# A change to a kernel

A Trainium2 kernel in raw Bass. Each change is traced through the code before it is run; then its result is given, and at the end why.

## The inputs

From the reference program:

~~~python
D_MODEL = 1024
BATCH = 1
SEQ = 256
DEPTH = 2
N_MEM = 256
N_MIXERS = 2
D_MIX = D_MODEL
ML_HEADS = 4
ML_HEAD_DIM = 192
ML_WIDTH = ML_HEADS * ML_HEAD_DIM
ML_CHUNK = 64
RG_WIDTH = 768
RG_BLOCKS = 8
RG_BLOCK_DIM = RG_WIDTH // RG_BLOCKS
RG_CONV = 4
RG_C = 8.0
XA_HEADS = 4
XA_HEAD_DIM = 64
XA_WIDTH = XA_HEADS * XA_HEAD_DIM
PEER_HEADS = 8
PEER_KEYS = 128
PEER_EXPERTS = PEER_KEYS * PEER_KEYS
PEER_HALF = 128
PEER_QDIM = 2 * PEER_HALF
PEER_TOPK = 16
PEER_TOK_BLOCK = 128
DN_ALPHA = (2 * DEPTH) ** 0.25
DN_BETA = (8 * DEPTH) ** -0.25
LN_EPS = 1e-5
N_A = (DEPTH + 1) // 2
N_B = DEPTH // 2
ML_IN = 4 * ML_WIDTH + 2 * ML_HEADS + XA_WIDTH
RG_IN = 2 * RG_WIDTH + XA_WIDTH
N_MIXERS_2 = 4
D_FF = 2816
EPS = 1e-6
S5_GROUP = 16
S5_GROUPS = D_MODEL // S5_GROUP
S5_STATE = 64
DT_MIN = 1e-3
DT_MAX = 1e-1
CONV_W = 31
GM_CHUNK = 128
GM_E = 2 * D_MODEL
GM_HEADS = 8
HEAD_DIM = 64
AT_HEADS = D_MODEL // HEAD_DIM
PATTERNS = ((128, 1), (512, 4), (2048, 16))
BLOCK = 128
def setup_inputs(seed=0):
    out = dict(first_inputs(seed))
    for name, value in second_inputs(seed + 1).items():
        if name != "x":
            out[name + "_2"] = value
    return out
def setup_inputs(seed=0):
    import zlib
    import numpy as np
    out = dict(_drawn_inputs(seed))
    spreads = {}
    factors = {'mlstm_norm_g': 8.0,
     'rglru_conv_b': 5.814,
     'rglru_b_a': 43.955,
     'rglru_b_x': 24.697,
     'peer_w_q': 5.595,
     'peer_subkeys': 5.583,
     'peer_u': 6.181,
     'peer_v': 5.592,
     's5_a_re_2': 200.0,
     's5_b_glu_2': 8.0,
     'cv_b_in_2': 8.0,
     'cv_dw_b_2': 5.117,
     'cv_ln_b_2': 8.0,
     'cv_b_out_2': 6.207,
     's5_a_im_2': 26.712,
     's5_log_dt_2': 28.576,
     's5_b_re_2': 37.168,
     's5_b_im_2': 36.848,
     's5_c_re_2': 37.264,
     's5_c_im_2': 37.32}
    for name, (base, spread) in spreads.items():
        noise = np.random.default_rng([zlib.crc32(name.encode()), seed]).standard_normal(out[name].shape)
        drawn = base * np.exp(spread * noise) if base else spread * noise
        out[name] = __import__('jax').numpy.asarray(drawn.astype(out[name].dtype))
    for name, factor in factors.items():
        out[name] = (out[name] * factor).astype(out[name].dtype)
    return out
~~~

## The kernel

This version passes the check below. Parts that the changes do not touch are left out, as marked.

~~~python
from contextlib import ExitStack
import numpy as np
import concourse.bass as bass
from concourse import mybir
ACT = mybir.ActivationFunctionType
ALU = mybir.AluOpType
AX = mybir.AxisListType.X
F32 = mybir.dt.float32
F32R = mybir.dt.float32r
U32 = mybir.dt.uint32
P = 128
S = 256
TT = S // P
D = 1024
KD = D // P
DEPTH = 2
ALPHA = (2 * DEPTH) ** 0.25
# ... lines 18 to 27 left out
PR_HEADS, PR_K = 8, 16
PR_KEYS = 128
FF = 2816
FF_T = FF // P
S5_J = 32
# ... lines 33 to 36 left out
BANKS = 4
HI_SLOTS = 6
U_SLOTS = V_SLOTS = 8
# ... lines 40 to 42 left out
        self.who, self.found, self.n = who, found, 0
    def step(self, label=None):
        self.n += 1
        if label is not None:
            self.found[label] = (self.who, self.n)
        return 1
def weight_plan(A):
# ... lines 50 to 52 left out
    def rows(name, w, r0, k, p=P):
# ... lines 54 to 65 left out
    def ffn(l, s):
# ... lines 67 to 69 left out
        for c in range(FF_T // 2):
            rows(f"w2.{l}{s}.{c}", A["ffn_w2_2"][l, s // 2], 256 * c, 2)
# ... lines 72 to 84 left out
    plan.append(("r.a", A["rglru_w_a"][0].rearrange("g i j -> i g j"), RG_D, RG_B, RG_D))
    plan.append(("r.i", A["rglru_w_x"][0].rearrange("g i j -> i g j"), RG_D, RG_B, RG_D))
# ... lines 87 to 91 left out
    for l in range(DEPTH):
        ffn(l, 0)
        if l == 0:
# ... lines 95 to 98 left out
            for c in range(4):
                rows(f"s.out{c}", A["s5_w_out_2"][0], 256 * c, 2)
        else:
            for c in range(4):
                columns(f"c.a{c}", A["cv_w_in_2"][0], 256 * c, 256)
                columns(f"c.g{c}", A["cv_w_in_2"][0], D + 256 * c, 256)
            for c in range(4):
                rows(f"c.out{c}", A["cv_w_out_2"][0], 256 * c, 2)
        ffn(l, 2)
    return plan
def slots_of(names, slots, start, fixed=()):
    at, last, fills = start, {}, {}
    place = {}
    for name in names:
        if (name[:3] == "w1." or name in ("s.in0", "c.a0")) and at % 2:
            at += 1
        for first, slot in fixed:
            while name == first and at % slots != slot:
                at += 1
        n = at % slots
        fills[n] = fills.get(n, 0) + 1
        place[name] = (n, fills[n], last.get(n))
        last[n] = name
        at += 1
    return place
def row_plan(A):
    g = [("mnorm", A["mlstm_norm_g"][0])]
    for i in range(DEPTH):
        g += [(f"ln1g{i}", A["ln1_g"][i]), (f"ln1b{i}", A["ln1_b"][i]), (f"ln2g{i}", A["ln2_g"][i]), (f"ln2b{i}", A["ln2_b"][i])]
    for l in range(DEPTH):
# ... lines 129 to 134 left out
COL_PRE, COL_D, COL_GLU, COL_BIN, COL_DWB, COL_LNG, COL_LNB = 0, 48, 56, 64, 80, 88, 96
COL_ROWS = 104
RG_CB, RG_BA, RG_BX, RG_LAM = 32, 40, 48, 56
def build(nc, A, out, known):
    found = {}
# ... lines 140 to 146 left out
    with ctx:
        base = {}
        def sb(name, shape, dt=F32):
            base[name] = -(-nc.sbuf_base // 32) * 32
            return ctx.enter_context(nc.sbuf_tensor(name, shape, dt))
        def over(name, which, at, *shape):
            return nc.alloc_sbuf_tensor_at(name, [P, *shape], F32R, offset=base[which] + 4 * at)
        names = (["pe_steps", "act_steps", "dve_steps", "pool_steps", "params", "tokens", "memory", "stored"]
                 + [f"weights{i}" for i in range(RING)] + [f"rows{i}" for i in range(ROWS)]
                 + [f"u_rows{i}" for i in range(U_SLOTS)] + [f"v_rows{i}" for i in range(V_SLOTS)]
                 + ["s5_b", "s5_c"])
        sems = {n: ctx.enter_context(nc.semaphore(n)) for n in names}
        pe_steps, act_steps, dve_steps, pool_steps, params, tokens, memory, stored, s5_b, s5_c = (
            sems[n] for n in ("pe_steps", "act_steps", "dve_steps", "pool_steps", "params", "tokens", "memory", "stored", "s5_b", "s5_c"))
        def by(label):
            who, n = known[label] if known is not None else ("pe_steps", 1)
            return sems[who], n
        def count_of(label):
            return by(label)[1]
        def landed(name, label):
            n = found.get(("count", name), 0) + 16
# ... lines 168 to 171 left out
        x_tok = sb("x_tok", [P, TT, D])
        x_fm = sb("x_fm", [P, KD, S])
        mix_fm = sb("mix_fm", [P, RG_B + 2, S])
        rowb = sb("rowb", [P, ROWS, D])
        k_mem = sb("k_mem", [P, DEPTH, 2, S])
        v_mem = sb("v_mem", [P, DEPTH, TT, XA_W])
# ... lines 178 to 182 left out
        skT = sb("skT", [P, 2 * DEPTH, PR_KEYS])
        mask32 = sb("mask32", [P, 32])
        iota16 = sb("iota16", [P, PR_K])
        stat = sb("stat", [P, 64])
        arena = sb("arena", [P, ARENA])
        ps = ctx.enter_context(nc.psum_tensor("ps", [P, BANKS, 512], F32))
        acc = ctx.enter_context(nc.psum_tensor("acc", [P, 2 * TT, 512], F32))
        def area(at, *shape):
            n = int(np.prod(shape))
            assert at + n <= ARENA, (at, shape)
            v = arena[:, at:at + n]
            if len(shape) == 2:
                v = v.rearrange("p (a b) -> p a b", b=shape[1])
            elif len(shape) == 3:
                v = v.rearrange("p (a b c) -> p a b c", b=shape[1], c=shape[2])
            elif len(shape) == 4:
                v = v.rearrange("p (a b c d) -> p a b c d", b=shape[1], c=shape[2], d=shape[3])
            return v
        def x_tile(t, k):
            return x_tok[:, t, 128 * k:128 * k + 128]
        block = ctx.enter_context(nc.Block())
        TE = Steps("pe_steps", found)
        AC = Steps("act_steps", found)
        VE = Steps("dve_steps", found)
# ... lines 207 to 209 left out
        tiles, tile_bank = [], {}
        def open_tile(name):
            i = len(tiles)
            if i >= BANKS:
                pe.wait_ge(*by("read " + tiles[i - BANKS]))
            tiles.append(name)
            tile_bank[name] = i % BANKS
            return ps[:, i % BANKS, :]
        def tile_of(e, name):
            engine_of[e.who].wait_ge(pe_steps, count_of("tile " + name))
            return ps[:, tile_bank[name], :]
        def chunk(name, e=None):
            _, _, p, k, n = chunks[chunk_at[name]]
            slot, fill, _ = ring_at[name]
            if e is not None:
                engine_of[e.who].wait_ge(sems[f"weights{slot}"], 16 * fill)
            return ring[0:p, slot, 0:k * n].rearrange("p (k n) -> p k n", k=k)
        def mm(o, l, r, first, last):
            return pe.matmul(o, l, r, start=first, stop=last)
# ... lines 229 to 235 left out
        def act_split(name):
            slot, fill, _ = ring_at[name]
            last = hi_at[name][2]
            if last is not None:
                act.wait_ge(pe_steps, count_of("used " + last))
            act.wait_ge(sems[f"weights{slot}"], 16 * fill)
            act.copy(parts(name)[0], flat(name, ring, slot)).then_inc(act_steps, AC.step("hi " + name))
        def dve_split(name):
            slot, fill, _ = ring_at[name]
            hi, lo = parts(name)
            dve.wait_ge(act_steps, count_of("hi " + name))
            dve.wait_ge(sems[f"weights{slot}"], 16 * fill)
            dve.tensor_tensor(lo, flat(name, ring, slot), hi.bitcast(F32), ALU.subtract).then_inc(dve_steps, VE.step("lo " + name))
# ... lines 249 to 258 left out
        def mm3(o, left, right, first, last):
            mm(o, left[0], right[0], first, False)
            mm(o, left[0], right[1], False, False)
            return mm(o, left[1], right[0], False, last)
        def row(name, e):
            i = rows_at[name]
            engine_of[e.who].wait_ge(sems[f"rows{i % ROWS}"], 16 * (i // ROWS + 1))
# ... lines 266 to 288 left out
        def release(name):
            found[f"used {name}"] = (TE.who, TE.n)
# ... lines 291 to 367 left out
        def act_attention_exps(i, p_of, heads):
            for h in heads:
                act.wait_ge(dve_steps, count_of(f"xmax{i}.{h}"))
                o = tile_of(AC, f"xs{i}.{h}")
                for t in range(TT):
                    act.activation(p_of(h)[:, t, :], o[:, 256 * t:256 * t + 256], ACT.Exp,
                                           bias=stat[:, 2 * h + t:2 * h + t + 1], scale=XA_DH ** -0.5,
# ... lines 375 to 381 left out
        def act_attention_out(i, m0):
            for pair in range(2):
                o = tile_of(AC, f"xo{i}.{pair}")
                act.copy(mix_fm[:, m0 + pair, :], o[:, 0:256]).then_inc(act_steps, AC.step(f"read xo{i}.{pair}"))
            found[f"xa{i} ready"] = (AC.who, AC.n)
# ... lines 387 to 392 stand in the diff
            for h in range(2):
                dve.bn_stats(ln_bn[:, t, h, :], x_tok[:, t, 512 * h:512 * h + 512]).then_inc(dve_steps, VE.step())
        def dve_ln_centred(t, g):
            dve.scalar_tensor_tensor(x_tok[:, t, :], x_tok[:, t, :], ln_ag[:, t, 0:1], row(g, VE), ALU.subtract, ALU.mult).then_inc(
                dve_steps, VE.step(f"row {g}"))
        def dve_ln_scaled(t, b, label):
            dve.scalar_tensor_tensor(x_tok[:, t, :], x_tok[:, t, :], ln_std[:, t:t + 1], row(b, VE), ALU.mult, ALU.add).then_inc(
                dve_steps, VE.step(label))
        def dve_mix_ln(i, t):
            g, b = f"ln1g{i}", f"ln1b{i}"
            dve.wait_ge(pe_steps, count_of(f"acc mix{i}.{t}"))
            dve_ln_sum(t)
# ... lines 405 to 414 left out
            dve.wait_ge(dve_steps, VE.n)
            dve_ln_scaled(t, b, f"x xp{i}.{t}")
            dve.wait_ge(dve_steps, VE.n)
            found[f"row {b}"] = (VE.who, VE.n)
# ... lines 419 to 426 stand in the diff
                dve_ln_stats(t)
                dve.wait_ge(dve_steps, VE.n)
                dve.bn_aggr(ln_ag[:, t, :], ln_bn[:, t, :, :].rearrange("p a b -> p (a b)")).then_inc(dve_steps, VE.step())
                dve.wait_ge(dve_steps, VE.n)
# ... lines 431 to 433 left out
            else:
# ... lines 435 to 441 left out
                found[f"x {('xrt', 'ffn00')[i]}.{t}"] = (VE.who, VE.n)
# ... lines 443 to 446 left out
        def x_transposed(name, e, out_of, scale=None, func=None):
            for c in range(KD // 2):
                who = (AC, VE)[c % 2]
                if who is not e:
                    continue
                o = tile_of(e, f"{name}.{c}")
                if scale is None:
                    dst = out_of[:, 2 * c:2 * c + 2, :].rearrange("p a b -> p (a b)")
                    ins = act.copy(dst, o) if e is AC else dve.tensor_copy(dst, o)
                    ins.then_inc(sems[e.who], e.step(f"read {name}.{c}"))
                else:
                    for k in range(2):
                        dst, sc = out_of[:, 2 * c + k, :], scale[:, 2 * c + k:2 * c + k + 1]
                        if e is AC:
                            ins = act.activation(dst, o[:, 256 * k:256 * k + 256], ACT.Copy, scale=sc)
                        else:
                            ins = dve.tensor_scalar(dst, o[:, 256 * k:256 * k + 256], sc, None, ALU.mult)
                        ins.then_inc(sems[e.who], e.step(f"read {name}.{c}"))
# ... lines 465 to 468 left out
        st_k = area(608, 2 * DEPTH, P)
        st_dt = area(1120, 2)
        st_d = area(1122, 32)
        mem_tok, mem_fm = area(2048, TT, D), area(23952, KD, S)
        def sp_inputs():
            nc.sync.dma_start(mem_tok, A["mem"][0].rearrange("(t p) d -> p t d", p=P)).then_inc(memory, landed("memory", "mem loaded"))
        def sp_weights():
            for i, (name, src, p, k, n) in enumerate(chunks):
                if i == 2:
                    nc.sync.dma_start(x_tok[:, :, :], A["x"][0].rearrange("(t p) d -> p t d", p=P)).then_inc(tokens, landed("tokens", "x loaded"))
                    nc.sync.wait_ge(memory, count_of("mem loaded"))
                slot, _, last = ring_at[name]
                if last is not None:
                    nc.sync.wait_ge(pe_steps, count_of("used " + last))
                nc.sync.dma_start(ring[0:p, slot, 0:k * n].rearrange("p (k n) -> p k n", k=k), src).then_inc(sems[f"weights{slot}"], landed(f"weights{slot}", f"chunk {name}"))
# ... lines 484 to 526 left out
        def dve_setup():
# ... lines 528 to 535 left out
            dve.tensor_copy(iota16[:, :], iota_i[:, 0:PR_K]).then_inc(dve_steps, VE.step())
# ... lines 537 to 672 left out
        def act_mlstm():
# ... lines 674 to 677 left out
            act.activation(g_e[0:4, :], g_e[0:4, :], ACT.Exp, scale=-1.0).then_inc(act_steps, AC.step())
# ... lines 679 to 681 left out
            for c in (1, 3, 5):
# ... lines 683 to 685 left out
                if c == 1:
                    act.wait_ge(dve_steps, count_of("guard sum"))
                    act.activation(g_e[0:4, :], g_e[0:4, :], ACT.Exp, scale=-1.0).then_inc(act_steps, AC.step("gates done"))
# ... lines 689 to 719 left out
        def dve_mlstm():
# ... lines 721 to 752 left out
            def value_chunk(c):
                o = tile_of(VE, f"m.{6 + c}").rearrange("p (t n) -> p t n", t=TT)
                at = 256 * c
                while at < 256 * c + 256:
# ... lines 757 to 820 left out
        u_ring, v_ring = area(0, U_SLOTS, D), area(8192, V_SLOTS, D)
        qT = area(20480, 2, 2, S)
        sc = area(16384, TT, 2 * PR_HEADS * PR_KEYS)
        diag = area(23952, PR_K, P)
# ... lines 825 to 827 left out
        sv, si_u, si_f = small(21784, 2, 2, PR_K), small(21848, 2, 2, PR_K), small(21912, 2, 2, PR_K)
        cand, eq = small(21976, 1, PR_K, PR_K)[0], area(22232, 2 * PR_K, PR_K)
        fv, fi = small(22744, 2, PR_K), small(22776, 2, PR_K)
        ab_u, ab_f, ids = area(22808, 2, PR_K), area(22840, 2, PR_K), area(22872, 2, PR_K)
        ix = small(22904, 4, PR_K)
# ... lines 833 to 838 stand in the diff
                    ins = mm(o[:, 256 * (t - ts[0]) + 128 * half:256 * (t - ts[0]) + 128 * half + 128],
                             qT[:, h % 2, half, tokens_of(t)], skT[:, 2 * i + half, :], True, True)
            return ins
        def pe_head_of_tile(i, h, t):
            w = chunk(f"wq{i}.{h}", TE)
# ... lines 844 to 852 left out
        def pe_peer(i):
# ... lines 854 to 868 left out
            for j in range(NJ):
                t = j // PR_HEADS
                if j == PR_HEADS:
                    pe.wait_ge(dve_steps, count_of(f"u used {PR_K * (NJ * i + j) - 1}"))
                for k in range(PR_K):
                    if j == 0 and k == 8:
                        query(2)
                        query_scores(2)
                    if j + 3 < PR_HEADS and k == (4 if j else 10):
                        query(j + 3)
                    if j + 3 < PR_HEADS and k == (10 if j else 14):
                        query_scores(j + 3)
# ... lines 881 to 900 stand in the diff
                act.wait_ge(dve_steps, count_of(f"nmax {i}.{j}"))
                act.activation(ex[b], fv[b], ACT.Exp, bias=nmx[b], accum_out=sm[b]).then_inc(act_steps, AC.step(f"ex {i}.{j}"))
            def read_head_of_tile(h, t):
                o = tile_of(AC, f"pq{i}.{h}.{t}")
                act.copy(qT[:, h, :, tokens_of(t)], o[:, 0:256].rearrange("p (a n) -> p a n", a=2)).then_inc(act_steps, AC.step(f"read pq{i}.{h}.{t}"))
                o = tile_of(AC, f"ps{i}.{h}.{t}")
                act.copy(sc[:, t, 256 * h:256 * h + 256], o[:, 0:256]).then_inc(act_steps, AC.step(f"read ps{i}.{h}.{t}"))
            for t in range(TT):
# ... lines 909 to 915 left out
                act_plain(f"xp{i}", t)
                for h in range(2 - t):
                    read_head_of_tile(h, t)
            def read_head(h):
                o = tile_of(AC, f"pq{i}.{h}")
                act.copy(qT[:, h % 2, :, :].rearrange("p a b -> p (a b)"), o).then_inc(act_steps, AC.step(f"read pq{i}.{h}"))
                o = tile_of(AC, f"ps{i}.{h}")
                act.copy(sc[:, :, 256 * h:256 * h + 256], o.rearrange("p (t n) -> p t n", t=TT)).then_inc(act_steps, AC.step(f"read ps{i}.{h}"))
            for j in range(NJ):
# ... lines 925 to 938 stand in the diff
                    numerators(1)
                if j + 3 < PR_HEADS:
                    read_head(j + 3)
                    if j == 1:
                        read_head_of_tile(1, 1)
                    if j + 3 == PR_HEADS - 1:
# ... lines 945 to 950 stand in the diff
            dve.wait_ge(dve_steps, VE.n)
            dve.max_index(out_i[:, a], out_v[:, a], s).then_inc(dve_steps, VE.step())
            dve.wait_ge(dve_steps, VE.n)
            dve.match_replace(s, out_v[:, a], s, NEG).then_inc(dve_steps, VE.step())
# ... lines 955 to 959 left out
        def dve_select(i, j):
            t, h, b = j // PR_HEADS, j % PR_HEADS, j % 2
            if h < 2:
                dve.wait_ge(act_steps, count_of(f"read ps{i}.{h}.{t}"))
            elif t == 0:
                dve.wait_ge(act_steps, count_of(f"read ps{i}.{h}"))
            for p in range(2):
                dve_topk(sv[b][:, p, :], si_u[b][:, p, :].bitcast(U32), sc[:, t, 256 * h + 128 * p:256 * h + 128 * p + 128])
            dve.tensor_scalar(si_f[b][:, 0, :], si_u[b][:, 0, :].bitcast(U32), float(PR_KEYS * i), None, ALU.add).then_inc(dve_steps, VE.step())
            dve.tensor_copy(si_f[b][:, 1, :], si_u[b][:, 1, :].bitcast(U32)).then_inc(dve_steps, VE.step())
            dve.tensor_tensor(cand, sv[b][:, 0, :].unsqueeze(2).to_broadcast([P, PR_K, PR_K]),
                                     sv[b][:, 1, :].unsqueeze(1).to_broadcast([P, PR_K, PR_K]), ALU.add).then_inc(dve_steps, VE.step())
            dve.wait_ge(dve_steps, VE.n)
            if j >= 2:
                dve.wait_ge(act_steps, count_of(f"ex {i}.{j - 2}"))
            dve_topk(fv[b], fi[b].bitcast(U32), cand.rearrange("p a b -> p (a b)"))
            dve.tensor_scalar(nmx[b], fv[b][:, 0:1], -1.0, None, ALU.mult).then_inc(dve_steps, VE.step(f"nmax {i}.{j}"))
            dve.tensor_scalar(ab_u[:, 0, :].bitcast(U32), fi[b].bitcast(U32), 4, None, ALU.logical_shift_right).then_inc(dve_steps, VE.step())
            dve.tensor_scalar(ab_u[:, 1, :].bitcast(U32), fi[b].bitcast(U32), 15, None, ALU.bitwise_and).then_inc(dve_steps, VE.step())
            dve.wait_ge(dve_steps, VE.n)
            dve.tensor_copy(ab_f, ab_u.bitcast(U32)).then_inc(dve_steps, VE.step())
            dve.wait_ge(dve_steps, VE.n)
            dve.tensor_tensor(eq, ab_f.rearrange("p a b -> p (a b)").unsqueeze(2).to_broadcast([P, 2 * PR_K, PR_K]),
                                     iota16[:, :].unsqueeze(1).to_broadcast([P, 2 * PR_K, PR_K]), ALU.is_equal).then_inc(dve_steps, VE.step())
            dve.wait_ge(dve_steps, VE.n)
            eq4 = eq.rearrange("p (a b) c -> p a b c", a=2)
            dve.tensor_tensor(eq4, eq4, si_f[b].unsqueeze(2).to_broadcast([P, 2, PR_K, PR_K]), ALU.mult).then_inc(dve_steps, VE.step())
            dve.wait_ge(dve_steps, VE.n)
            dve.tensor_reduce(ids.rearrange("p a b -> p (a b)"), eq, AX, ALU.add).then_inc(dve_steps, VE.step())
            dve.wait_ge(dve_steps, VE.n)
            if j >= 4:
                dve.wait_ge(pe_steps, count_of(f"v used {PR_K * (NJ * i + j - 4) + PR_K - 1}"))
            dve.scalar_tensor_tensor(ix[j % 4].bitcast(U32), ids[:, 0, :], float(PR_KEYS), ids[:, 1, :], ALU.mult, ALU.add).then_inc(dve_steps, VE.step(f"ix {i}.{j}"))
            dve.wait_ge(dve_steps, VE.n)
        def x_row(t):
            return (acc[:, 2:4, :] if t == 0 else ps[:, 0:2, :]).rearrange("p a b -> p (a b)")
        def act_x_row(i, t):
# ... lines 997 to 1000 left out
            for half in range(2):
                act.copy(x_row(t)[:, 512 * half:512 * half + 512], x_tok[:, t, 512 * half:512 * half + 512]).then_inc(act_steps, AC.step(f"x row {i}.{t}"))
        def dve_dots(i, j, k0, k1):
            t, b = j // PR_HEADS, j % 2
            if k0 == 0 and j >= 2:
                dve.wait_ge(act_steps, count_of(f"gelu {i}.{j - 2}"))
            if k0 == 0 and j % PR_HEADS == 0:
                dve.wait_ge(act_steps, count_of(f"x row {i}.{t}"))
            for k in range(k0, k1):
                g = PR_K * (NJ * i + j) + k
                dve.wait_ge(sems[f"u_rows{g % U_SLOTS}"], 16 * (g // U_SLOTS + 1))
                r = u_ring[:, g % U_SLOTS, :]
                dve.tensor_tensor_reduce(r, r, x_row(t), 1.0, 0.0, ALU.mult, ALU.add, dots[b][:, k:k + 1]).then_inc(dve_steps, VE.step(f"u used {g}"))
            found[f"dots {i}.{j}{coef_part(j, k1 - 1)[1]}"] = (VE.who, VE.n)
        def dve_coef(i, j, k=0):
            b = j % 2
            picks, part = coef_part(j, k)
            if k == 0:
                dve.wait_ge(act_steps, count_of(f"ex {i}.{j}"))
                dve.reciprocal(sm[b], sm[b]).then_inc(dve_steps, VE.step())
                dve.wait_ge(dve_steps, VE.n)
            dve.wait_ge(act_steps, count_of(f"gelu {i}.{j}{part}"))
            if j >= 2:
                dve.wait_ge(act_steps, count_of(f"diag {i}.{j - 2}.{PR_K - 1}"))
# ... lines 1025 to 1056 stand in the diff
        u_table, v_table = (A[n].rearrange("l e d -> (l e) d") for n in ("peer_u", "peer_v"))
        def pool_peer(i):
            def gather(j, k, ring_, sem_, slots, used, table):
                g = PR_K * (NJ * i + j) + k
                if g >= slots:
                    pool.wait_ge(*by(f"{used} used {g - slots}"))
                pool.indirect_dma_start(ring_[:, g % slots, :], None, table,
                                                  bass.IndirectOffsetOnAxis(ix[j % 4][:, k:k + 1].bitcast(U32), 0),
                                                  element_offset=0).then_inc(sems[f"{sem_}{g % slots}"], landed(f"{sem_}{g % slots}", f"{sem_} {g}"))
            def values(j, k):
# ... lines 1067 to 1070 left out
                at = PR_K * (j - 1) + k
                if j < NJ - 1:
                    return [at]
                if j == NJ - 1:
                    first = PR_K * (j - 1)
# ... lines 1076 to 1079 left out
            for j in range(NJ + 1):
                if j < NJ:
                    pool.wait_ge(dve_steps, count_of(f"ix {i}.{j}"))
                for k in range(PR_K):
                    if j < NJ:
                        gather(j, k, u_ring, "u_rows", U_SLOTS, "u", u_table)
                    for v in values(j, k):
                        gather(v // PR_K, v % PR_K, v_ring, "v_rows", V_SLOTS, "v", v_table)
# ... lines 1088 to 1091 left out
        def pe_rglru():
            for c in range(4):
                w = chunk(f"r.x{c}", TE)
                if c == 0:
                    pe_token_halves("xrt", "r.x0", lambda half: w[:, :, half * RG_D:half * RG_D + RG_D], RG_D)
# ... lines 1097 to 1121 left out
        def act_rglru():
            R = slice(0, RG_D)
            act.wait_ge(dve_steps, count_of("abs lam"))
            act.activation(sp_c[R, 1, :], sp_c[R, 1, :], ACT.Exp, scale=-1.0).then_inc(act_steps, AC.step())
# ... lines 1126 to 1133 left out
            for b in range(RG_B):
                act.activation(a_t[R, b, :], r_g[R, b, :], ACT.Exp, scale=sp_c[R, 2, b:b + 1]).then_inc(act_steps, AC.step())
                act.activation(th[R, b, :], r_g[R, b, :], ACT.Tanh, scale=sp_c[R, 3, b:b + 1]).then_inc(act_steps, AC.step())
# ... lines 1137 to 1139 left out
            act.activation(l1[R, :, :], l1[R, :, :], ACT.Exp, scale=-0.5).then_inc(act_steps, AC.step())
            act.wait_ge(act_steps, AC.n)
            act.activation(th[R, :, :], th[R, :, :], ACT.Sqrt, scale=2.0).then_inc(act_steps, AC.step("sqrt parts"))
# ... lines 1143 to 1191 left out
        hn = area(0, TT, D)
# ... lines 1193 to 1203 left out
        def acc_rows(t):
            return acc[:, 2 * t:2 * t + 2, :].rearrange("p a b -> p (a b)")
        def acc_half(t, half):
            return acc[:, 2 * t + half, :]
        def act_post(n, src, t, gain, ready, junk):
# ... lines 1209 to 1217 left out
            act.activation(psq[:, t:t + 1], psq[:, t:t + 1], ACT.Sqrt, scale=1.0 / (D * gain ** 2), bias=eps_of(gain)).then_inc(
                act_steps, AC.step(f"pstd {n}.{t}"))
        def dve_post(n, src, t, tmp, ready, last):
# ... lines 1221 to 1234 left out
            dve.scalar_tensor_tensor(x_tok[:, t, :], tmp[:, t, :], psq[:, t:t + 1], x_tok[:, t, :], ALU.mult, ALU.add).then_inc(
# ... lines 1236 to 1238 left out
        def act_square_mean(n, t, junk):
            act.wait_ge(dve_steps, count_of(f"x {n}.{t}"))
            act.wait_ge(act_steps, AC.n)
            act.activation(junk, x_tok[:, t, :], ACT.Square, accum_out=ssq[:, t:t + 1]).then_inc(act_steps, AC.step())
            act.wait_ge(act_steps, AC.n)
            act.wait_ge(dve_steps, count_of("eps"))
            act.activation(ssq[:, t:t + 1], ssq[:, t:t + 1], ACT.Sqrt, scale=1.0 / D, bias=eps_of(1.0)).then_inc(act_steps, AC.step(f"std {n}.{t}"))
# ... lines 1246 to 1265 left out
        def act_halves(n, t):
            for half in range(2):
                o = tile_of(AC, f"{n}t.{t}.{half}")
                for q in range(4):
                    m = 4 * half + q
                    act.activation(x_hi[:, m, tokens_of(t)], o[:, P * q:P * q + P], ACT.Copy, scale=pre_scale(n)[:, m:m + 1]).then_inc(
                        act_steps, AC.step(f"x hi {n}.{t}.{half}"))
# ... lines 1273 to 1281 left out
        def dve_normed(n, t):
            dve_root(n, t)
            dve.tensor_scalar(hn[:, t, :], x_tok[:, t, :], ssq[:, t:t + 1], None, ALU.mult).then_inc(dve_steps, VE.step(f"hn {n}.{t}"))
        def act_feature_half(n, t):
            o = tile_of(AC, f"{n}t.{t}.0")
            for q in range(4):
                act.activation(x_fm[:, q, tokens_of(t)], o[:, P * q:P * q + P], ACT.Copy, scale=pre_scale(n)[:, q:q + 1]).then_inc(
                    act_steps, AC.step(f"read {n}t.{t}.0"))
        def act_plain(n, t):
            for half in range(2):
                o = tile_of(AC, f"{n}t.{t}.{half}")
                act.copy(x_fm[:, 4 * half:4 * half + 4, tokens_of(t)], o.rearrange("p (k n) -> p k n", k=4)).then_inc(
                    act_steps, AC.step(f"read {n}t.{t}.{half}"))
# ... lines 1295 to 1341 left out
        junk_f = area(2048, D)
        UNITS = [(c, t) for c in range(FF_T // 2) for t in range(TT)]
        def ffn_chunks(l, s):
            up = [f"{w}.{l}{s}.{c}" for c in range(FF_T // 2) for w in ("w1", "w3")]
            return up + [f"w2.{l}{s}.{c}" for c in range(FF_T // 2)]
        def pe_ffn(l, s, before, nxt, tail):
# ... lines 1348 to 1383 left out
            for c in range(whole):
                down(c, range(TT)).then_inc(pe_steps, TE.step(f"used w2.{l}{s}.{c}"))
# ... lines 1386 to 1391 left out
            for c in range(whole, FF_T // 2):
# ... lines 1393 to 1395 left out
                if c < FF_T // 2 - 1:
                    ins.then_inc(pe_steps, TE.step(f"used w2.{l}{s}.{c}"))
# ... lines 1398 to 1401 left out
        def act_ffn(l, s, nxt, after=()):
            n = f"ffn{l}{s}"
            names = ffn_chunks(l, s)
# ... lines 1405 to 1409 left out
            for i, (c, t) in enumerate(UNITS):
                if i < 2:
                    act_split(names[4 + i])
                elif i > 2:
                    act_split(names[3 + i])
# ... lines 1415 to 1419 left out
                act.activation(sg[:, i % 4, :], o[:, 0:256], ACT.Silu, scale=ssq[:, t:t + 1]).then_inc(act_steps, AC.step(f"silu {n}.{i}"))
# ... lines 1421 to 1424 left out
            for name in names[3 + len(UNITS):] + list(after):
                act_split(name)
            act_boundary(n, nxt, acc_half, 0.5, acc_ready(n), junk_f)
        def dve_ffn(l, s, nxt, after=()):
            n = f"ffn{l}{s}"
            names = ffn_chunks(l, s)
# ... lines 1431 to 1437 left out
            for i, (c, t) in enumerate(UNITS):
                if i < 2:
                    dve_split(names[4 + i])
                elif i > 2:
                    dve_split(names[3 + i])
# ... lines 1443 to 1453 left out
            for name in names[3 + len(UNITS):] + list(after):
                dve_split(name)
            dve_boundary(n, nxt, acc_half, tmp_f, acc_ready(n))
        def pe_out(n, names, lhs, nxt, ready, ready_second=None, lhs_split=None):
            n_all = sum(chunks[chunk_at[c]][3] for c in names)
            for t in range(TT):
# ... lines 1460 to 1462 left out
                for name in names:
# ... lines 1464 to 1477 left out
                    if t and name != names[-1]:
                        ins.then_inc(pe_steps, TE.step(f"used {name}"))
# ... lines 1480 to 1493 left out
        S5_G = S5_J // 4
# ... lines 1495 to 1502 left out
        bbz = area(14336, 2, 2, 4, P)
        bbk = area(16384, S5_L, 2, S5_J, 16)
        cpu = area(20480, S5_L + 1, 2, S5_J, 16)
        b_raw = area(9216, 2, S5_J, 16)
        c_raw = area(10240, 2, KD, P)
        d_tmp1 = acc[:, 1:3, :].rearrange("p a (j h) -> p a j h", h=16)
        d_tmp2 = area(1024, 2, S5_J, 16)
        p_tmp1, p_tmp2 = area(4096, 2, S5_J, 16), area(5120, 2, S5_J, 16)
        sgm = area(2048, KD, S)
        z_hi, z_lo = over("z_hi", "arena", 0, KD, S), over("z_lo", "arena", 6144, KD, S)
        u4 = mix_fm[:, 0:KD, :].rearrange("p a (b c) -> p (a b) c", c=S5_C)
        y_fm = x_fm
        y_lo = (k_mem[:, :, :, :].rearrange("p a b c -> p (a b c)").rearrange("p (j c) -> p j c", c=S5_C),
                v_mem[:, :, :, :].rearrange("p a b c -> p (a b c)").rearrange("p (j c) -> p j c", c=S5_C))
        d_eye = v_mem[:, :, :, :].rearrange("p a b c -> p (a b c)").rearrange("p (j o) -> p j o", o=32)
        TWO_PI = 6.2831850
        Y_ACT = (2, 1)
        def s5v(k):
            if k < 16:
                return skT[:, :, :].rearrange("p a b -> p (a b)")[:, S5_J * k:S5_J * k + S5_J]
            return mix_fm[:, KD + (k - 16) // 8, S5_J * (k % 8):S5_J * (k % 8) + S5_J]
# ... lines 1524 to 1537 left out
        def pe_s5():
# ... lines 1539 to 1590 left out
            pe.wait_ge(dve_steps, count_of("acc ffn00 read"))
# ... lines 1592 to 1609 left out
            for c in range(4):
                if c:
                    glu.append(open_tile(f"s.g{c}"))
# ... lines 1613 to 1619 left out
        def u4_rows(e, c):
            o = tile_of(e, f"s.u{c}")
            for m in range(S5_L):
                for q in range(4):
# ... lines 1624 to 1626 left out
                    ins.then_inc(sems[e.who], e.step(f"read s.u{c}"))
# ... lines 1628 to 1656 left out
        def act_s5_whole(g):
            act.wait_ge(pool_steps, count_of(f"ang {g}"))
            act.activation(whole, ang, ACT.Copy, bias=ROUND).then_inc(act_steps, AC.step())
            act.wait_ge(act_steps, AC.n)
            act.activation(whole, whole, ACT.Copy, bias=-ROUND).then_inc(act_steps, AC.step(f"whole {g}"))
        def act_s5_cs(g):
# ... lines 1663 to 1666 left out
            act.activation(cs[:, b, 1, :, :], ang, ACT.Sin, scale=TWO_PI / 2).then_inc(act_steps, AC.step())
# ... lines 1668 to 1670 left out
            act.activation(cs[:, b, 0, :, :], cs[:, b, 1, :, :], ACT.Copy, scale=-2.0, bias=1.0).then_inc(act_steps, AC.step())
            act.wait_ge(act_steps, AC.n)
            act.activation(cs[:, b, 1, :, :], ang, ACT.Sin, scale=TWO_PI).then_inc(act_steps, AC.step(f"cs {g}"))
        def act_s5():
# ... lines 1675 to 1680 left out
            act.activation(s5v(V_SIN), s5v(V_ANG), ACT.Sin, scale=TWO_PI).then_inc(act_steps, AC.step())
            act.activation(s5v(V_COS), s5v(V_ANG), ACT.Sin, scale=TWO_PI / 2).then_inc(act_steps, AC.step("sines"))
            act_s5_whole(0)
            act_s5_cs(0)
            for part in range(2):
# ... lines 1686 to 1690 left out
                for m in range(0, KD, 4):
                    o = tile_of(AC, f"s.c{part}{m}").rearrange("p (j two h) -> p two j h", two=2, h=16)
                    for two in range(2):
                        r = slice(64 * two, 64 * two + 64)
                        act.activation(cpu[r, 0, part, 4 * m:4 * m + 16, :], o[r, two, :, :], ACT.Copy,
                                       scale=-1.0 if part else 1.0).then_inc(act_steps, AC.step(f"read s.c{part}{m}"))
# ... lines 1697 to 1762 left out
        def pool_s5():
            pool.wait_ge(pe_steps, count_of("acc ffn00.1"))
# ... lines 1765 to 1801 left out
        def c_power(eng, E, k, t1, t2):
            states = near_states if E is VE else of_states
            eng.tensor_tensor(t1, cpu[:, 0, :, :, :], states(V_AR[k]), ALU.mult).then_inc(sems[E.who], E.step())
            eng.tensor_tensor(t2, cpu[:, 0, :, :, :], states(V_AI[k]), ALU.mult).then_inc(sems[E.who], E.step())
            eng.wait_ge(sems[E.who], E.n)
            eng.tensor_tensor(cpu[:, k, 0, :, :], t1[:, 0, :, :], t2[:, 1, :, :], ALU.add).then_inc(sems[E.who], E.step())
            eng.tensor_tensor(cpu[:, k, 1, :, :], t1[:, 1, :, :], t2[:, 0, :, :], ALU.subtract).then_inc(sems[E.who], E.step())
            eng.wait_ge(sems[E.who], E.n)
# ... lines 1810 to 1816 left out
        def dve_s5_params():
# ... lines 1818 to 1886 left out
            dve.wait_ge(dve_steps, count_of("acc ffn00 read"))
# ... lines 1888 to 2013 left out
        def act_products(n_f, f, k0, k1):
            act.wait_ge(dve_steps, count_of(f"read c.{f}"))
            for k in range(k0, k1):
                i = CV_TAPS * n_f + k
                if i >= 8:
                    act.wait_ge(pool_steps, count_of(f"product used {i - 8}"))
                act.activation(c_prod[:, i % 8, :], z_pad[:, f, k:k + S], ACT.Copy, scale=tap_of(f, k)).then_inc(act_steps, AC.step(f"product {i}"))
        def pool_conv():
            for n_f, (f, taps_here) in enumerate(POOL_WORK):
                at = CV_TAPS * n_f
                for k in range(2):
# ... lines 2025 to 2029 left out
                    else:
                        pool.tensor_copy(to, c_prod[:, (at + k) % 8, :]).then_inc(pool_steps, PO.step(f"product used {at + k}"))
                for k in range(2, taps_here):
# ... lines 2033 to 2035 left out
                    pool.tensor_tensor(to, to, c_prod[:, (at + k) % 8, :], ALU.add).then_inc(pool_steps, PO.step(f"product used {at + k}"))
# ... lines 2037 to 2040 left out
        def act_conv():
            n = "mid11"
            act.wait_ge(pe_steps, count_of("acc ffn10.1"))
            for k in range(15):
                act.activation(c_diag[:, k, :], ident[:, :], ACT.Copy, scale=tap_of(PE_TAP, k)).then_inc(act_steps, AC.step(f"tap {k}"))
# ... lines 2046 to 2054 left out
            for k in range(15, CV_TAPS):
                act_products(len(POOL_TAPS), SHARED, min(k - 15, POOL_SHARE), min(k - 14, POOL_SHARE))
                act.wait_ge(pe_steps, count_of(f"tap used {k - 15}"))
                act.activation(c_diag[:, k % 15, :], ident[:, :], ACT.Copy, scale=tap_of(PE_TAP, k)).then_inc(act_steps, AC.step(f"tap {k}"))
            act_products(len(POOL_TAPS), SHARED, CV_TAPS - 15, POOL_SHARE)
            act.wait_ge(pe_steps, count_of(f"tap used {CV_TAPS - 1}"))
# ... lines 2061 to 2072 left out
            for t in range(TT):
                for k in range(KD):
                    act.wait_ge(dve_steps, count_of(f"normed c{t}.{k // 4}"))
                    act.activation(c_tile(t)[:, k, :], c_tile(t)[:, k, :], ACT.Silu, bias=col[:, COL_LNB + k:COL_LNB + k + 1],
                                   scale=col[:, COL_LNG + k:COL_LNG + k + 1]).then_inc(act_steps, AC.step(f"c silu {t}.{k}"))
            for name in ffn_chunks(1, 2)[:2]:
                act_split(name)
            act_boundary(n, "ffn12", out_half, 1.0, lambda t: f"c out {t}", c_sq[:, 0:4, :].rearrange("p a b -> p (a b)"))
        def dve_conv():
            n = "mid11"
            dve.memset(z_pad[:, :, 0:CP], 0.0).then_inc(dve_steps, VE.step())
            dve.memset(ones_d, 1.0 / D).then_inc(dve_steps, VE.step())
# ... lines 2085 to 2089 left out
            def taps(f, k0, k1):
                for k in range(k0, k1):
# ... lines 2092 to 2147 left out
            for name in ffn_chunks(1, 2)[:2]:
                dve_split(name)
            def out_rows(t):
                dve.wait_ge(pe_steps, count_of(f"acc {n}.{t}"))
                dve.tensor_tensor(tmp_c[:, t, :], acc_rows(t), row("cvbout", VE), ALU.add).then_inc(dve_steps, VE.step(f"c out {t}"))
                dve.wait_ge(dve_steps, VE.n)
                found["row cvbout"] = (VE.who, VE.n)
            dve_boundary(n, "ffn12", out_half, area(0, TT, D), lambda t: f"c out {t}", out_rows)
        def out_half(t, half):
            return tmp_c[:, t, 512 * half:512 * half + 512]
        def pool_rows(a, b):
            plan = row_plan(A)
            for i in range(a, b):
# ... lines 2161 to 2164 left out
                pool.dma_start(rowb[:, i % ROWS, 0:w], src.partition_broadcast(P)).then_inc(sems[f"rows{i % ROWS}"], landed(f"rows{i % ROWS}", f"row loaded {name}"))
        @block.tensor
        def _(_):
# ... lines 2168 to 2175 left out
            for i in range(DEPTH):
# ... lines 2177 to 2186 left out
        def _(_):
# ... lines 2188 to 2192 left out
            for i in range(DEPTH):
                if i == 0:
                    act_mlstm()
                else:
                    act_plain("xrt", 1)
# ... lines 2198 to 2210 stand in the diff
                act_split(name)
            act_halves("ffn00", 1)
            act_square_mean("ffn00", 1, junk_f)
            act_ffn(0, 0, "mid01")
            act_s5()
            act_ffn(0, 2, "ffn10", ffn_chunks(1, 0)[:2])
# ... lines 2217 to 2220 left out
        def _(_):
# ... lines 2222 to 2224 left out
            for i in range(DEPTH):
# ... lines 2226 to 2230 left out
            dve_halves("ffn00", 1)
            for name in ffn_chunks(0, 0)[2:4]:
                dve_split(name)
            dve_root("ffn00", 1)
            dve_ffn(0, 0, "mid01")
            dve_s5()
            dve_ffn(0, 2, "ffn10", ffn_chunks(1, 0)[:2])
# ... lines 2238 to 2255 left out
        def _(sync):
            sp_inputs()
            sp_weights()
            for t in range(TT):
                sync.wait_ge(dve_steps, count_of(f"x end.{t}"))
                sync.dma_start(out[0, P * t:P * t + P, :], x_tok[:, t, :]).then_inc(stored, landed("stored", "stored"))
# ... lines 2262 to 2269 left out
def kernel(**inputs):
    import concourse.bacc as bacc
    from concourse.bass_utils import run_bass_kernel_spmd
    def program(known):
        nc = bacc.Bacc("TRN2", target_bir_lowering=False, num_devices=1)
        A = {n: nc.dram_tensor(f"in_{n}", inputs[n].shape, F32, kind="ExternalInput").ap() for n in _INS}
        out = nc.dram_tensor("out", (1, S, D), F32, kind="ExternalOutput").ap()
# ... lines 2277 to 2282 left out
~~~

## The check

Each version is built for the chip and then run in the instruction-level simulator with its race detector on. The run must end, and the outputs must be finite and agree with the reference within bounds. A version can fail by a data race, a semaphore race, a deadlock, NaN or inf, wrong values, a read of memory that it has not written, or a refusal by the build. The simulator fills memory that was never written with NaN and refuses most reads of bytes that still belong to an earlier tile.

## Change 1, to the kernel above

~~~diff
--- before.py
+++ after.py
@@ -387,6 +387,8 @@
         x_hi, x_lo = over("x_hi", "x_fm", 0, KD, S), over("x_lo", "mix_fm", 0, KD, S)
         ln_bn, ln_ag, ln_std = (stat[:, 0:24].rearrange("p (t a b) -> p t a b", t=2, a=2),
                                 stat[:, 24:28].rearrange("p (t b) -> p t b", t=2), stat[:, 28:30])
+        def dve_ln_joined(t):
+            dve.tensor_tensor(x_tok[:, t, :], x_tok[:, t, :], acc_rows(t), ALU.add).then_inc(dve_steps, VE.step())
         def dve_ln_sum(t):
             dve.scalar_tensor_tensor(x_tok[:, t, :], x_tok[:, t, :], ALPHA, acc_rows(t), ALU.mult, ALU.add).then_inc(dve_steps, VE.step())
         def dve_ln_stats(t):
@@ -419,8 +421,11 @@
         def dve_peer_ln(i, t, part):
             g, b = f"ln2g{i}", f"ln2b{i}"
             if part == 0:
-                dve.wait_ge(pe_steps, count_of(f"v used {PR_K * (NJ * i + PR_HEADS * (t + 1)) - 1}"))
-                dve_ln_sum(t)
+                dve.wait_ge(pe_steps, count_of(f"v summed {i}.{t}"))
+                if t:
+                    dve_ln_joined(t)
+                else:
+                    dve_ln_sum(t)
                 dve.wait_ge(dve_steps, VE.n)
                 found[f"acc peer{i} read"] = (VE.who, VE.n)
             elif part == 1:
@@ -833,6 +838,15 @@
         ex, dots, gel, coef = small(22968, 2, PR_K), small(23000, 2, PR_K), small(23032, 2, PR_K), small(23064, 2, PR_K)
         nmx, sm = small(23096, 2, 1), small(23098, 2, 1)
         NJ = TT * PR_HEADS
+        DVE_ROWS = {NJ - 2: (3, 6, 9, 12, 15), NJ - 1: (2, 5, 9, 11, 13, 15)}
+        LAST_ROWS = ((PR_HEADS - 1, PR_K - 1), (NJ - 1, max(k for k in range(PR_K) if k not in DVE_ROWS[NJ - 1])))
+        T0_AT = 4
+        def on_dve(j, k):
+            return k in DVE_ROWS.get(j, ())
+        def last_diag(j, k):
+            while on_dve(j, k):
+                j -= 1
+            return j
         def scores(i, o, h, ts):
             for t in ts:
                 for half in range(2):
@@ -881,20 +895,31 @@
                     if j == 1 and k == 12:
                         pe_head_of_tile(i, 1, 1)
                         release(f"wq{i}.1")
-                    if j == NJ - 1 and k == 10:
+                    if j == NJ - 1 and k == T0_AT:
                         pe_tokens(("xrt", "ffn00")[i], 0)
+                    if on_dve(j, k):
+                        continue
                     g = PR_K * (NJ * i + j) + k
                     pe.wait_ge(act_steps, count_of(f"diag {i}.{j}.{k}"))
                     pe.wait_ge(sems[f"v_rows{g % V_SLOTS}"], 16 * (g // V_SLOTS + 1))
                     for half in range(2):
                         ins = mm(acc[:, 2 * t + half, :], diag[:, k, :], v_ring[:, g % V_SLOTS, 512 * half:512 * half + 512],
-                                 j % PR_HEADS == 0 and k == 0, j % PR_HEADS == PR_HEADS - 1 and k == PR_K - 1)
+                                 j % PR_HEADS == 0 and k == 0, (j, k) in LAST_ROWS)
                     ins.then_inc(pe_steps, TE.step(f"v used {g}"))
+                    found[f"v summed {i}.{t}"] = (TE.who, TE.n)
             found[f"acc peer{i}"] = (TE.who, TE.n)
         def coef_part(j, k):
             if 0 < j < NJ - 1:
                 return slice(0, PR_K), ""
             return (slice(0, 8), " first") if k < 8 else (slice(8, PR_K), "")
+        def act_first_tile(i):
+            if i == 0:
+                act_plain("xrt", 0)
+            else:
+                act_halves("ffn00", 0)
+                for name in ffn_chunks(0, 0)[:2]:
+                    act_split(name)
+                act_square_mean("ffn00", 0, junk_f)
         def act_peer(i):
             def numerators(j):
                 b = j % 2
@@ -925,14 +950,18 @@
                 b = j % 2
                 for k in range(PR_K):
                     picks, part = coef_part(j, k)
+                    if j == NJ - 1 and k == 8:
+                        act_first_tile(i)
                     if k == picks.start:
                         act.wait_ge(dve_steps, count_of(f"dots {i}.{j}{part}"))
                         act.activation(gel[b][:, picks], dots[b][:, picks], ACT.Gelu).then_inc(act_steps, AC.step(f"gelu {i}.{j}{part}"))
                         act.wait_ge(dve_steps, count_of(f"coef {i}.{j}{part}"))
                         if j == PR_HEADS + 2:
                             act_sqrt(f"peer{i}.0", ln_std[:, 0:1])
+                    if on_dve(j, k):
+                        continue
                     if j:
-                        act.wait_ge(pe_steps, count_of(f"v used {PR_K * (NJ * i + j - 1) + k}"))
+                        act.wait_ge(pe_steps, count_of(f"v used {PR_K * (NJ * i + last_diag(j - 1, k)) + k}"))
                     act.activation(diag[:, k, :], ident[:, :], ACT.Copy, scale=coef[b][:, k:k + 1]).then_inc(act_steps, AC.step(f"diag {i}.{j}.{k}"))
                 if j == 0:
                     read_head(2)
@@ -945,6 +974,8 @@
                         act_x_row(i, 1)
                 if j + 2 < NJ:
                     numerators(j + 2)
+                if j == NJ - 4:
+                    act.activation(x_tok[:, 1, :], x_tok[:, 1, :], ACT.Copy, scale=ALPHA).then_inc(act_steps, AC.step(f"x scaled {i}"))
         def dve_topk(out_v, out_i, s):
             a, b = slice(0, 8), slice(8, 16)
             dve.max(out_v[:, a], s).then_inc(dve_steps, VE.step())
@@ -1025,32 +1056,64 @@
             dve.scalar_tensor_tensor(coef[b][:, picks], ex[b][:, picks], sm[b], gel[b][:, picks], ALU.mult, ALU.mult).then_inc(
                 dve_steps, VE.step(f"coef {i}.{j}{part}"))
             dve.wait_ge(dve_steps, VE.n)
+        def dve_value_rows(i, j, k0, k1):
+            for k in range(k0, k1):
+                if not on_dve(j, k):
+                    continue
+                g = PR_K * (NJ * i + j) + k
+                dve.wait_ge(act_steps, count_of(f"x scaled {i}"))
+                dve.wait_ge(sems[f"v_rows{g % V_SLOTS}"], 16 * (g // V_SLOTS + 1))
+                dve.scalar_tensor_tensor(x_tok[:, 1, :], v_ring[:, g % V_SLOTS, :], coef[j % 2][:, k:k + 1], x_tok[:, 1, :],
+                                         ALU.mult, ALU.add).then_inc(dve_steps, VE.step(f"v used {g}"))
+                dve.wait_ge(dve_steps, VE.n)
         def dve_peer(i):
             dve_select(i, 0)
             dve_mix_ln(i, 1)
-            for j in range(NJ):
-                if j == NJ - 1:
-                    dve_coef(i, j - 1)
+            for j in range(NJ - 1):
                 dve_dots(i, j, 0, 2)
-                if 0 < j < NJ - 1:
+                if j:
                     dve_coef(i, j - 1, 8 if j == 1 else 0)
                 dve_dots(i, j, 2, 4)
                 if PR_HEADS + 2 <= j < PR_HEADS + 5:
                     dve_peer_ln(i, 0, (0, 2, 3)[j - PR_HEADS - 2])
                 dve_dots(i, j, 4, 8)
-                if j in (0, NJ - 1):
+                if j == 0:
                     dve_dots(i, j, 8, 10)
                     dve_coef(i, j)
-                if j + 1 < NJ:
-                    dve_select(i, j + 1)
+                dve_select(i, j + 1)
                 if j == PR_HEADS + 2:
                     dve_peer_ln(i, 0, 1)
-                dve_dots(i, j, 10 if j in (0, NJ - 1) else 8, PR_K)
-            dve_coef(i, NJ - 1, 8)
+                dve_dots(i, j, 10 if j == 0 else 8, PR_K)
+            last = NJ - 1
+            dve_coef(i, last - 1)
+            dve_dots(i, last, 0, 5)
+            dve_value_rows(i, last - 1, 0, 4)
+            dve_dots(i, last, 5, 7)
+            dve_value_rows(i, last - 1, 4, 7)
+            dve_dots(i, last, 7, 8)
+            dve_value_rows(i, last - 1, 7, 10)
+            dve_dots(i, last, 8, 9)
+            dve_value_rows(i, last - 1, 10, 13)
+            dve_dots(i, last, 9, 10)
+            dve_coef(i, last)
+            dve_value_rows(i, last - 1, 13, PR_K)
+            dve_dots(i, last, 10, 11)
             if i == DEPTH - 1:
                 dve_halves("ffn00", 0)
-                for name in ffn_chunks(0, 0)[:2]:
-                    dve_split(name)
+            dve_dots(i, last, 11, 12)
+            dve_value_rows(i, last, 0, 3)
+            dve_dots(i, last, 12, 13)
+            if i == DEPTH - 1:
+                dve_split(ffn_chunks(0, 0)[0])
+            dve_dots(i, last, 13, 14)
+            dve_value_rows(i, last, 3, 6)
+            dve_dots(i, last, 14, 15)
+            if i == DEPTH - 1:
+                dve_split(ffn_chunks(0, 0)[1])
+            dve_dots(i, last, 15, PR_K)
+            dve_coef(i, last, 8)
+            dve_value_rows(i, last, 8, PR_K)
+            if i == DEPTH - 1:
                 dve_root("ffn00", 0)
             for part in range(4):
                 dve_peer_ln(i, 1, part)
@@ -2198,13 +2261,6 @@
                     act_rglru()
                 act_sqrt(f"mix{i}.0", ln_std[:, 0:1])
                 act_peer(i)
-                if i == 0:
-                    act_plain("xrt", 0)
-                else:
-                    act_square_mean("ffn00", 0, junk_f)
-                    act_halves("ffn00", 0)
-                    for name in ffn_chunks(0, 0)[:2]:
-                        act_split(name)
                 act_sqrt(f"peer{i}.1", ln_std[:, 1:2])
             act.wait_ge(pe_steps, count_of("acc peer1"))
             for name in ffn_chunks(0, 0)[2:4]:
~~~

### Trace

1. Hunks in order.
- `dve_ln_joined` adds `acc_rows(t)` into `x_tok[:, t]`.
- `dve_peer_ln` part 0 waits on a new label `v summed {i}.{t}`; t=1 uses the joined form.
- `DVE_ROWS`, `LAST_ROWS`, `T0_AT`, `on_dve` and `last_diag` are new.
- In `pe_peer` the tile-0 transposes move from k=10 to k=4 of j=15; DVE rows are skipped; the stop flag follows `LAST_ROWS`.
- `act_first_tile` now runs inside `act_peer`, at j=15, k=8. For i=1 it holds `act_halves`, two splits and `act_square_mean` with `junk_f`.
- The diag loop skips DVE rows and waits through `last_diag`.
- ACT scales `x_tok[:, 1]` by ALPHA after j=12.
- `dve_value_rows` is new, and the last trip of `dve_peer` is unrolled.
- The old tail of the ACT block is removed.

2. New labels. For t=0, j=0..7 holds no DVE row, so `v summed i.0` is the step of row 7.15. For t=1 the DVE rows of j=15 are 2, 5, 9, 11, 13, 15, so the largest remaining k is 14. `LAST_ROWS` gives (7,15) and (15,14), and `v summed i.1` is the step of 15.14. The label, the stop flag and the last issued matmul agree.

3. Value rows and the pool. Do the gathers wait on the right semaphore? `pool.wait_ge(*by(f"{used} used {g - slots}"))` takes the engine from the label, and DVE rows record `v used {g}` with `VE`. Row 15.1 waits for 14.9, a DVE row, and `by` returns dve_steps for it. Other users take pe_steps by hand. The diag wait for 15.3 goes through `last_diag(14, 3)`, which is 13 because 14.3 is a DVE row; 15.9 also goes to 13. The `ix` wait reaches at most j-4=11, with no DVE rows. These all close.

4. The scaled residual. `x scaled` is written by ACT after j=12. `dve_value_rows` waits `count_of(f"x scaled {i}")` before each row, and each row ends with `dve.wait_ge(dve_steps, VE.n)`, so the read-modify-writes of `x_tok[:, 1]` are ordered. The ACT read of that tile for `x row` precedes on the same queue, and it is ordered because the dots of j=8 wait for it and ACT waits for those dots before it scales. The joined sum then adds `acc` to ALPHA·x plus the DVE rows, which is arithmetically right. The operands (SBUF row, [P,1] coefficient, SBUF row) are legal for VectorE.

5. Deadlock around j=15. DVE: dots 0..9 with value rows of 14 between, then coef first. ACT then makes diag 15.0, 1, 3, 4, 6, 7 and enters `act_first_tile`, which waits for PE's transposes at k=4. PE needs diag 0, 1, 3 and v rows 15.0, 15.1, 15.3; their slots were last used by 14.8, 14.9, 14.11. 14.9 is consumed before dots 8, so nothing holds them. `dve_halves("ffn00", 0)` on DVE waits on ACT, and that ACT work needs no later DVE step. v row 15.4 needs 14.12, a DVE row consumed before dots 9; 15.7 needs 14.15, consumed before dots 10. The body of `values` for the last trips is partly left out; the printed waits form no cycle.

6. PSUM banks of the moved transposes. `x_row(1)` is `ps[:, 0:2, :]`, read by dots up to k=15. Formerly k=10 came after diag 15.8 and 15.9, which need coef part two and so all the dots. Now k=4 needs only coef part one, after dots 9, while dots 10..15 still read banks 0 and 1. The new tiles go to `i % BANKS`, and `open_tile` waits only for the reader of the tile four back. The tile count before this point and the body of `pe_tokens` are left out, so whether the banks are 0/1 or 2/3 cannot be settled. This stays open.

7. `junk_f` in the moved `act_square_mean`, i=1. `junk_f = area(2048, D)` covers arena elements 2048 to 3071. `u_ring = area(0, U_SLOTS, D)` puts slot 2 at exactly 2048 to 3071. Row 15.10 has g = 16·(16·1+15)+10 = 506, and 506 % 8 = 2. So `dve_dots(i, last, 10, 11)` reads and overwrites slot 2: `dve.tensor_tensor_reduce(r, r, x_row(t), ...)`.

Does anything make ACT's Square wait for that instruction? ACT's last DVE wait before `act_first_tile` is `coef 1.15 first`. On DVE, `dve_coef(i, last)` comes first, then `dve_value_rows(i, last - 1, 13, PR_K)`, then dots 10. The coefficient count is therefore below the count of dots 10.

8. Following the rest of that ACT chain. `act_halves` waits, through `tile_of`, on PE transposes issued after diag 15.3; PE's inputs there are diag steps and v rows, whose slots were freed by 14.8 to 14.11, all earlier than dots 10. `act_split` waits on a weights semaphore and, only where its slot was filled before, on PE, neither tied to u rows in any printed line. `act_square_mean` itself waits for `x ffn00.0`, set when tile 0's norm ended around j=12, then on ACT's own count and on `eps`. No wait covers `u used 506`.

In the old text this Square followed all of `act_peer`, hence `coef 1.15`, hence dots 15. That order went with the removed block. The Trainium skill's overview states that engines are independent and meet only through semaphores, with unsynced access to one memory a real hazard.

9. Other side of the same overlap. The gather of u row 506 also writes slot 2. Its slot was freed by row 15.2, and ACT has no wait on that DMA's semaphore. DVE's wait on it precedes dots 10, which is itself unordered with ACT. For i=0, `act_plain("xrt", 0)` writes only `x_fm`, so the conflict belongs to i=1.

10. Weighing. Labels, coefficients, slot reuse and the printed waits hold up. The bank question of step 6 is possible but unproven. The `junk_f` overlap is on printed lines: ACT writes elements 2048..3071 while DVE's dots 10 of layer 1 may be reading and writing them, and no wait orders the two. A wait hidden in `pe_tokens` or in the split helpers could only rescue it if it led back, directly or through another engine, to a late DVE step. The forecast is a data race reported on the arena.

Verdict before the run: it fails with a data race (chance of passing: 12 in 100).

### Result

The version failed with a data race.

~~~text
PsumBankConflict: PSUM bank conflict (core 0): PE WRITE(ps) and the earlier DVE READ(ps) both use PSUM bank 0, partitions 0-31, and nothing orders them: the earlier instruction is DVE instruction #1106 and engine PE is only synchronized with DVE instructions through #1102.
Prior Instruction I-13565 : DVE TENSOR_TENSOR_REDUCE wait:S[u_rows3]>=512 out=[dt.float32@arena_set+3072:[[26000, 128], [1, 1024]], dt.float32@arena_set+23027:[[26000, 128], [1, 1]]] in=[dt.float32@arena_set+3072:[[26000, 128], [1, 1024]], dt.float32@ps_set:[[2048, 128], [1, 1024]], 0, 1] isa_opcode=174 verify=True op_name=TENSOR_TENSOR_REDUCE rd1_en=True subdim=0 shape=CustomDveShape.TTSS imm2=0.0 row=1 perf_max=0 stateful=False 
Current Instruction I-1841 :  PE Matmult wait:S[act_steps]>=143 out=[dt.float32@ps_set:[[2048, 128], [1, 128]]] in=[dt.float32@ident_set:[[128, 128], [1, 128]], dt.float32@x_tok_set+512:[[2048, 128], [1, 128]]] start_tensor_calc=True stop_tensor_calc=True is_transpose=True tile_size=(128, 128) tile_position=(0, 0) 
~~~

## Trying a fix

Step 6 left this open; the message settles it. The DVE read is row 15.11 of layer 0: `dots` column 23027 and u slot 3. It reads `x_row(1)`, banks 0 and 1. The PE write transposes `x_tok` column 512, the second tile-0 half, into bank 0, so the first half very likely sits in bank 3. `T0_AT = 4` places these transposes after `coef` part one only, and `open_tile` waits just for the tile four back. They need banks 2 and 3. Skipping the ring there, then completing four skips, keeps the early start and later bank positions; moving `x_row` would depend on each layer's ring phase. Steps 7 and 8 found the same slip in `junk_f`, which needs a wait for u row 15.10.

~~~diff
--- before.py
+++ after.py
@@ -287,4 +287,9 @@
                     i = mm(o[:, n * t:n * t + n], lhs[:, k, 128 * t:128 * t + 128], w[:, k, 0:n], k == 0, k == KD - 1)
             i.then_inc(pe_steps, TE.step(f"tile {name}"))
+        def skip_banks(count):
+            for _ in range(count):
+                name = f"skipped {len(tiles)}"
+                open_tile(name)
+                found[f"read {name}"] = (TE.who, TE.n)
         def release(name):
             found[f"used {name}"] = (TE.who, TE.n)
@@ -897,5 +902,8 @@
                         release(f"wq{i}.1")
                     if j == NJ - 1 and k == T0_AT:
+                        skipped = (2 - len(tiles)) % BANKS
+                        skip_banks(skipped)
                         pe_tokens(("xrt", "ffn00")[i], 0)
+                        skip_banks(-skipped % BANKS)
                     if on_dve(j, k):
                         continue
@@ -920,4 +928,5 @@
                 for name in ffn_chunks(0, 0)[:2]:
                     act_split(name)
+                act.wait_ge(dve_steps, count_of(f"u used {PR_K * (NJ * i + NJ - 1) + 10}"))
                 act_square_mean("ffn00", 0, junk_f)
         def act_peer(i):
~~~

Both tile-0 halves now take banks 2 and 3 in either layer, away from the row that the late dots read. Each skipped entry first waits for the read label of the tile four back, and its own read label names PE steps already issued. The new ACT wait closes no cycle, since dots 10 precedes `dve_halves`. Left-out helpers such as `pe_tokens`, and the place of the split outputs, could still hide a race; that risk is moderate. Chance of passing: 70 in 100.

The patched version passed the check.

The pass confirms the two parts together, not each alone; it was not run on a chip. The patch cures the reported conflict and keeps `T0_AT = 4`. The Square wait gives up the overlap of `act_square_mean` with DVE work up to row 15.10 of layer 1. The skipped entries carry no label of the late dots, but the next tiles in banks 0 and 1 come after PE's wait for diag 15.8, hence after the second coefficient part and all the dots. That `pe_tokens` opens just two tiles here rests on left-out lines, at which the try guessed.

## Why change 1 failed

The rule comes from the message and the Trainium skill's PSUM page: TensorE writing and VectorE reading one bank and quadrant at once raises an error and mostly gives the reader wrong data. `x_row` takes its banks directly and no printed line registers the token row as a tile, so `open_tile` did not protect it. At the old k=10, PE came after diag 15.8, hence after the second coefficient part and all dots. A chip would be harmed when the two overlap (not run).

The trace in hindsight. The right outcome was reached by another pair: step 7 settled on `junk_f`, while the message names PE against DVE on bank 0. Step 6 had described that pair correctly and left it open for want of the tile count and `pe_tokens`. Its choice between banks 0/1 and 2/3 was too narrow: the message puts the second half in bank 0, so in layer 0 the halves most likely took banks 3 and 0. Step 7's overlap holds in the printed lines, but no run shows it; the patched version orders it with a wait for u row 15.10. Step 3 is false in "15.9 also goes to 13": row 15.9 is in `DVE_ROWS[NJ - 1]`, so it is skipped and has no diag wait. Step 5 rests partly on the left-out bodies of `values` and `dve_halves`, step 8 on that of `pe_tokens`.

To carry over. When a PSUM-writing block is moved earlier, list which readers its old place waited for, including reads of banks that the tile allocator does not know about, and check for each that some wait still covers it or that the block writes other banks.
